# A change to a kernel

A Trainium2 kernel in raw Bass. Each change is traced through the code before it is run; then its result is given, and at the end why.

## The inputs

From the reference program:

~~~python
D_MODEL = 1024
BATCH = 1
SEQ = 512
DEPTH = 1
N_HEADS_A = 8
HEAD_DIM = 64
N_KV_GROUPS = 2
Q_PER_GROUP = N_HEADS_A // N_KV_GROUPS
D_ATTN = N_HEADS_A * HEAD_DIM
D_KV = N_KV_GROUPS * HEAD_DIM
CMP_BLOCK = 32
CMP_STRIDE = 16
CMP_HIDDEN = 256
SLC_BLOCK = 64
N_SELECT = 16
N_LOCAL = 2
WINDOW = 512
Q_CHUNK = 128
ATTN_SCALE = HEAD_DIM ** -0.5
NEG = -1e30
FORCE_SCORE = 1e4
D_RNN = D_MODEL
N_RNN_BLOCKS = 16
RNN_BLOCK = D_RNN // N_RNN_BLOCKS
CONV_WIDTH = 4
LRU_C = 8.0
D_FF = 4 * D_MODEL
EPS = 1e-6
IN_SIZES = (D_ATTN, D_KV, D_KV, D_KV, D_KV, D_KV, D_KV, N_HEADS_A * 3, D_RNN, D_RNN, D_MODEL, D_MODEL)
IN_SPLITS = tuple(int(v) for v in np.cumsum(IN_SIZES)[:-1])
D_IN = int(sum(IN_SIZES))
FOURIER_WIDTH = D_MODEL // 2
FOURIER_GROUPS = 4
FOURIER_GROUP_CH = FOURIER_WIDTH // FOURIER_GROUPS
SSM_WIDTH = D_MODEL // 2
SSM_GROUP_CH = 16
SSM_GROUPS = SSM_WIDTH // SSM_GROUP_CH
SSM_STATE = 64
DT_MIN = 1e-3
DT_MAX = 1e-1
N_BRANCHES = 2
MOE_GROUPS = 8
def setup_inputs(seed=0):
    out = dict(first_inputs(seed))
    for name, value in second_inputs(seed + 1).items():
        if name != "x":
            out[name + "_2"] = value
    return out
def setup_inputs(seed=0):
    import zlib
    import numpy as np
    out = dict(_drawn_inputs(seed))
    spreads = {}
    factors = {'norm1_w': 3.29,
     'cmp_pos_k': 8.0,
     'lru_b_a': 8.0,
     'lru_b_i': 8.0,
     'mix_norm_g_2': 3.502,
     'ssm_A_re_2': 8.0,
     'ffn_norm_g_2': 3.037,
     'router_group_b_2': 4.107,
     'router_expert_b_2': 6.521,
     'final_norm_g_2': 2.838}
    for name, (base, spread) in spreads.items():
        noise = np.random.default_rng([zlib.crc32(name.encode()), seed]).standard_normal(out[name].shape)
        drawn = base * np.exp(spread * noise) if base else spread * noise
        out[name] = __import__('jax').numpy.asarray(drawn.astype(out[name].dtype))
    for name, factor in factors.items():
        out[name] = (out[name] * factor).astype(out[name].dtype)
    return out
~~~

## The kernel

This version passes the check below. Parts that the changes do not touch are left out, as marked.

~~~python
import math
from contextlib import ExitStack
import numpy as np
import concourse.bass as bass
from concourse import mybir
F32 = mybir.dt.float32
I32 = mybir.dt.int32
U32 = mybir.dt.uint32
ACT = mybir.ActivationFunctionType
ALU = mybir.AluOpType
AX = mybir.AxisListType
P = 128
# ... lines 13 to 60 left out
        before = self.taken[b]
# ... lines 62 to 65 left out
    def ap(self, *name):
        b = self.at[name][0]
        return self.ps[:, 512 * b:512 * b + 512]
# ... lines 69 to 71 left out
    def free(self, *name):
        b, _, _, n = self.at[name]
        return self.s_free[b], n
# ... lines 75 to 85 left out
        self.before = {}
        self.ended = {}
        n = {}
        latest = {}
        for name, slot in plan:
# ... lines 91 to 103 left out
def program(nc, A, out):
    with ExitStack() as ctx:
# ... lines 106 to 108 left out
        def S(name):
            if name not in sems:
                sems[name] = ctx.enter_context(nc.semaphore(name))
            return sems[name]
        def dram(n, shape):
            return nc.dram_tensor(n, shape, F32).ap()
# ... lines 115 to 117 left out
        yo_d = dram("yo_d", (512, 512))
# ... lines 119 to 126 left out
        X = al(4, 1024)
# ... lines 128 to 132 left out
        H = al(8, 512)
# ... lines 134 to 181 left out
        halfb, sp, nab, z2, m4sp = small(16), small(8), small(8), small(8), small(8)
# ... lines 183 to 221 left out
        U = view(zone, 14336, 32, 64)
        Sp = view(zone, 16384, 2, 32, 64)
        Vf = view(WR[2], 0, 4, 4, 256)
        YS = view(zone, 4096, 32, 64)
        yT = view(zone, 0, 4, 512)
# ... lines 227 to 283 left out
        W = Slots(plan)
        tokens = ck("tok").rearrange("p (a b) -> p a b", a=2)
        EW = [A[n].rearrange("e (p t) n -> e p (t n)", p=P) for n in ("eg", "eu", "ed")]
        def loaded(*name):
            slot, n = W.at[name]
            return S(f"w{slot}"), n
        def slot(*name):
            return SLOT[W.at[name][0]]
        T = Psum(PS, [S(f"full{b}") for b in range(8)], [S(f"free{b}") for b in range(8)])
        def open_tile(pe, name, b, shares=1, table=T):
            b, before = table.new(name, b, shares)
            if before:
                pe.wait_ge(table.s_free[b], before)
            return PS[:, 512 * b:512 * b + 512]
        def tensor_program(pe):
            def chain(out, pieces, name, table=T):
                for k, (lhsT, rhs) in enumerate(pieces):
                    ins = pe.matmul(out, lhsT, rhs, start=k == 0, stop=k == len(pieces) - 1)
                ins.then_inc(table.f(*name), 1)
            def turned(n, i, src, banks):
                for h in range(2):
                    o = open_tile(pe, ("T", n, i, h), banks[h])
# ... lines 306 to 324 left out
            def dense(tile, name, m, b, shares=1):
                o = open_tile(pe, tile, b, shares)
                if m % 4 == 0:
                    pe.wait_ge(*loaded(name, m // 4))
# ... lines 329 to 347 left out
            pe.wait_ge(*loaded("winF", 0))
# ... lines 349 to 354 left out
            pe.wait_ge(*loaded("winN", 0))
# ... lines 356 to 360 left out
            def dense_steps(tile, name, m):
                o = open_tile(pe, tile, next_bank())
                pe.wait_ge(*loaded(name, m // 4))
# ... lines 364 to 394 left out
            def compress():
                for kv in range(2):
                    yield 1
                    w1 = view(slot("cw1", kv), 0, 16, 256)
                    pe.wait_ge(*loaded("cw1", kv))
# ... lines 400 to 495 left out
            def any_bank():
                ring[0] += 1
                return (ring[0] - 1) % 8
            pe.wait_ge(*loaded("mya", 0))
# ... lines 500 to 505 left out
            for m in range(8):
                w, at_ = slot("myr", m // 4), 1024 * (m % 4)
                o = open_tile(pe, ("yr", m), any_bank())
                pe.wait_ge(*loaded("myr", m // 4))
# ... lines 510 to 513 left out
            for i in range(4):
                for nh in range(2):
                    o = open_tile(pe, ("wo1", i, nh), nh)
                    if i == 0:
                        pe.wait_ge(*loaded("wo1", nh))
                    for k in range(8):
                        if i and nh == 0 and k == 4:
                            pe.wait_ge(*T.free("wo1", i - 1, 0))
                            pe.wait_ge(*T.free("wo1", i - 1, 1))
                            turned(1, i - 1, X, (2, 3))
                        ins = pe.matmul(o, MG1[:, k, 128 * i:128 * i + 128], wo[nh][:, k, :], start=k == 0, stop=k == 7)
                    ins.then_inc(T.f("wo1", i, nh), 1)
            for nh in range(2):
                W.ended[("wo1", nh)] = ("wo1", 3, nh)
            ring[0] = 4
            pe.wait_ge(*loaded("m1", 0))
            half_tile(1, ("m1", 0), "m1", 0, 0, any_bank())
            for nh in range(2):
                pe.wait_ge(*T.free("wo1", 3, nh))
            turned(1, 3, X, (2, 3))
            half_tile(1, ("m1", 1), "m1", 1, 0, any_bank())
            half_tile(1, ("m1", 0), "m1", 0, 1)
            half_tile(1, ("m1", 1), "m1", 1, 1)
            def mlp_in():
                yield 2
                for m in range(2, 32):
                    dense(("m1", m), "m1", m, any_bank())
                    yield 1
            def ssm():
                yield from pause(8)
                flat = BB.rearrange("p a b c -> p a (b c)")
                for c in range(8):
                    mb = MB2[c % 2]
                    o1 = open_tile(pe, ("mb", c, 0), any_bank())
                    o2_ = open_tile(pe, ("mb", c, 1), any_bank())
# ... lines 549 to 557 left out
                    for q in range(4):
                        gg = 4 * c + q
                        o = open_tile(pe, ("z", gg), any_bank())
                        cols = slice(16 * gg, 16 * gg + 16)
# ... lines 562 to 577 left out
            for s_ in range(7):
                pe.wait_ge(*loaded("m2", s_))
                w = view(slot("m2", s_), 0, 4, 1024)
# ... lines 581 to 589 left out
                W.ended[("m2", s_)] = s_
# ... lines 591 to 593 left out
            pe.wait_ge(*loaded("m2", 7))
            pe.wait_ge(S("ht"), 32)
            w = view(slot("m2", 7), 0, 4, 1024)
# ... lines 597 to 604 left out
            W.ended[("m2", 7)] = 7
            mix_norm(1)
            ring[0] = 0
            pe.wait_ge(*loaded("z2", 0))
            half_tile(2, ("z2", 0), "z2", 0, 0, any_bank())
            mix_norm(2)
            half_tile(2, ("z2", 1), "z2", 1, 0, any_bank())
            half_tile(2, ("z2", 2), "z2", 2, 0, any_bank())
            mix_norm(3)
            half_tile(2, ("z2", 3), "z2", 3, 0, any_bank())
            for m in range(4):
                half_tile(2, ("z2", m), "z2", m, 1)
            for m in range(4, 8):
                dense(("z2", m), "z2", m, any_bank())
            for ri, name in enumerate(("mbr", "mbi")):
                w = view(slot(name, 0), 0, 32, 128)
                pe.wait_ge(*loaded(name, 0))
                pe.wait_ge(S("u2"), 128)
                for g8 in range(4):
                    o = open_tile(pe, ("v", ri, g8), any_bank(), 2)
                    for q in range(8):
                        g = 8 * g8 + q
                        ins = pe.matmul(o[:, 64 * q:64 * q + 64], w[:, g, :], U[:, g, :], start=True, stop=True)
                    ins.then_inc(T.f("v", ri, g8), 1)
                W.ended[(name, 0)] = ("v", ri, 3)
            for m in range(4, 8):
                pe.wait_ge(*T.free("z2", m))
            for i in range(4):
                for gp in range(2):
                    o = open_tile(pe, ("vf", i, gp), any_bank())
                    for q in range(2):
                        ins = pe.matmul(o[:, 256 * q:256 * q + 256], ufT[:, 2 * gp + q, 128 * i:128 * i + 128], ck("cs"), start=True, stop=True)
                    ins.then_inc(T.f("vf", i, gp), 1)
# ... lines 638 to 687 stand in the diff
            for m in range(4):
# ... lines 689 to 700 stand in the diff
            pe.wait_ge(*loaded("wo2", 1))
            wo = [view(slot("wo2", nh), 0, 8, 512) for nh in range(2)]
            rw = RW.rearrange("p (a b) -> p a b", a=8)
            def project(i, nh, ks):
# ... lines 705 to 712 left out
            def turn(i, nh):
                pe.wait_ge(*T.free("wo2", i, nh))
                for part in ((0,), (1, 2))[nh]:
                    o = open_tile(pe, ("xr2", i, part), (2, 3, 7)[part])
                    for n, k in enumerate(TURNS[part]):
                        ins = pe.transpose(o[:, 128 * n:128 * n + 128], X[:, i, 128 * k:128 * k + 128], ident)
                    ins.then_inc(T.f("xr2", i, part), 1)
            def logits(i, nh):
# ... lines 721 to 723 left out
                for part in ((0,), (1, 2))[nh]:
                    pe.wait_ge(*T.free("xr2", i, part))
                for k in range(4 * nh, 4 * nh + 4):
                    ins = pe.matmul(T.ap("lg", i)[:, 0:72], H[:, k, 128 * i:128 * i + 128], rw[:, k, :], start=k == 0, stop=k == 7)
# ... lines 728 to 779 left out
            W.ended[("wo2", 0)] = ("wo2", 3, 0)
            W.ended[("wo2", 1)] = ("wo2", 3, 1)
# ... lines 782 to 796 left out
            for q in range(PAIRS):
                pe_pair(pe, T, q, lambda n: loaded("ex", 6 * q + n), lambda n: slot("ex", 6 * q + n), any_bank, ("gather", q % 2, 16 * ((q + 1) // 2)))
                if q == 0:
                    o = open_tile(pe, ("wtab",), any_bank())
# ... lines 801 to 804 left out
                for n in range(6):
                    W.ended[("ex", 6 * q + n)] = (("g", q), ("g", q), ("u", q), ("u", q), ("d", q, 1), ("d", q, 1))[n]
            pe_spread(pe, PAIRS - 1, any_bank)
# ... lines 808 to 814 left out
        def pe_spread(pe, q, bank):
# ... lines 816 to 818 left out
            for i in range(4):
                for nh in range(2):
                    o = open_tile(pe, ("sp", q, i, nh), bank())
                    pe.matmul(o, OH[q - WIDE][:, i, :], YE[:, 512 * nh:512 * nh + 512], start=True, stop=True).then_inc(T.f("sp", q, i, nh), 1)
        def pe_pair(pe, table, q, ready, weight, bank, gathered):
            x = XT
            if table is R_pair or q:
                g = XG[gathered[1]].rearrange("p (b a) -> p b a", b=8)
                pe.wait_ge(S(f"{gathered[0]}{gathered[1]}"), gathered[2])
                for hf in range(2):
                    o = open_tile(pe, ("xt", q, hf), bank(), 1, table)
# ... lines 830 to 832 left out
            for mat, name in enumerate(("g", "u")):
                o = open_tile(pe, (name, q), bank(), 1, table)
# ... lines 835 to 847 left out
            o = open_tile(pe, ("at", q), bank(), 1, table)
# ... lines 849 to 854 left out
            if q == PAIRS - 1:
                both = [open_tile(pe, ("d", q, nh), bank(), 1, table) for nh in range(2)]
# ... lines 857 to 868 left out
            for nh in range(2):
                o = open_tile(pe, ("d", q, nh), bank(), 1, table)
# ... lines 871 to 877 left out
        PTN = [(q, kb) for q, (i, jp, ty) in enumerate(QUADS) for kb in range(i + 1)]
        PTC = {t: c for c, t in enumerate(PTN)}
        def scalar_program(act):
            def square(src, scratch, total, sem):
                act.activation(scratch, src, ACT.Square, scale=1.0 / 32, accum_out=total).then_inc(S(sem), 1)
            def turn_out(n, i, gain):
                act.wait_ge(*T.full("T", n, i, 1))
                for k in range(4):
                    ins = act.activation(H[:, 4 + k, 128 * i:128 * i + 128], T.ap("T", n, i, 1)[:, 128 * k:128 * k + 128], ACT.Copy,
                                         scale=gain[:, 4 + k:5 + k])
                ins.then_inc(T.s("T", n, i, 1), 1)
            def copy(name, dst, src=None):
                act.wait_ge(*T.full(*name))
# ... lines 891 to 900 stand in the diff
                if i == 2:
                    act.wait_ge(S("const"), 32)
                if i > 1:
                    turn_out(0, i - 2, sm("n1"))
            turn_out(0, 2, sm("n1"))
            turn_out(0, 3, sm("n1"))
            for c in range(2):
                act.dma_start(y_d[512 * c:512 * c + 512, :], A["x"]).then_inc(S("y_init"), 16)
            act.wait_ge(S("lam"), 1)
            act.activation(lam_e, nab, ACT.Tanh, scale=1.0 / 16).then_inc(S("lam_tanh"), 1)
            for m in (0, 2):
                copy(("q", m), qT[:, m, :])
            copy(("k", 0), kT[:, 0, :])
            for m in range(4):
                copy(("kc", m), KC[m // 2][0:64, m % 2, :], T.ap("kc", m)[0:64, :])
# ... lines 916 to 924 left out
            def recurrent():
                for half in range(2):
                    for q in range(5):
                        if q < 4:
# ... lines 929 to 932 left out
                            copy(("xr", m), XR[m % 2][:, 3:515])
# ... lines 934 to 987 left out
            def cmp_scores():
                for i in range(4):
                    for h in range(2):
# ... lines 991 to 995 left out
                        if h == 0:
                            copy(("ct", i, 0), PCT[0:31, :, 128 * i:128 * i + 128],
                                 T.ap("ct", i, 0)[0:31, :].rearrange("p (a b) -> p a b", a=4))
            def attention():
# ... lines 1000 to 1011 left out
                for q, (i, jp, ty) in enumerate(QUADS):
# ... lines 1013 to 1017 left out
                    for kb in range(i + 1):
                        c = PTC[(q, kb)]
                        if c % 2 == 0:
                            if c > 1:
                                act.wait_ge(S("pv"), c - 1)
                            copy(("pt", c), PTR[0])
                        yield 1
                        if more and kb == 0:
                            scores(2 * q + 3)
                        yield 1
            def attention_branch():
                yield from compress()
                yield from cmp_scores()
# ... lines 1031 to 1037 stand in the diff
                    act.wait_ge(*T.free("wo1", i, nh))
                square(X[:, i, :], used[:, i, :], norm_v[1][:, i:i + 1], "norm_sq")
                if i:
                    turn_out(1, i - 1, sm("n2"))
            turn_out(1, 3, sm("n2"))
# ... lines 1043 to 1049 left out
            def ssm():
                act.wait_ge(*T.full("wo1", 3, 1))
                act.dma_start(BB.rearrange("p a b c -> p (a b c)"), A["bb"]).then_inc(S("bc"), 16)
                act.dma_start(CC.rearrange("p a b c -> p (a b c)"), A["cc"]).then_inc(S("bc"), 16)
# ... lines 1054 to 1061 left out
                for c in range(8):
                    td, mb, gs, st = TD2[c % 2], MB2[c % 2], slice(4 * c, 4 * c + 4), S(f"st{c % 2}")
# ... lines 1064 to 1069 left out
                    for n in range(2):
                        copy(("mb", c, n), td[:, n, :])
                    act.wait_ge(*T.free("mb", c, 0))
                    act.dma_start(mbr_d[:, gs, :], four(td[:, 0, :])).then_inc(st, 16)
                    act.wait_ge(*T.free("mb", c, 1))
                    act.dma_start(mbi_d[:, gs, :], four(td[:, 1, :])).then_inc(st, 16)
                    act.wait_ge(S("mcm"), c + 1)
                    act.dma_start(mcr_d[:, gs, :], four(mb[:, 0, :])).then_inc(st, 16)
                    act.dma_start(mci_d[:, gs, :], four(mb[:, 1, :])).then_inc(st, 16)
# ... lines 1079 to 1081 left out
                    for q in range(4):
                        gg = 4 * c + q
                        copy(("z", gg), Zt[0:16, 272 * q:272 * q + 272], T.ap("z", gg)[0:16, 0:272])
# ... lines 1085 to 1088 left out
                    act.dma_start(z_d[:, gs, :], Zt[0:16, :].rearrange("p (a b) -> p a b", a=4)).then_inc(st, 16)
                    yield
            weave(mlp_in(), ssm())
            def row_load(name):
                act.dma_start(row, A[name].partition_broadcast(P)).then_inc(S("row"), 16)
# ... lines 1094 to 1097 left out
            def sums(i):
                for nh in range(2):
                    act.wait_ge(*T.free("m2", i, nh))
                    square(X[:, i, 512 * nh:512 * nh + 512], XN[:, i, 512 * nh:512 * nh + 512], half_v[:, 2 * i + nh:2 * i + nh + 1], "half_sq")
# ... lines 1102 to 1104 left out
            def sum_b(i):
                act.wait_ge(S("xb"), i + 1)
                square(X[:, i, :], XN[:, i, :], norm_v[2][:, i:i + 1], "norm_sq")
# ... lines 1108 to 1131 left out
            act.dma_start(RW, A["rw"]).then_inc(S("rw"), 16)
            act.dma_start(RB, A["rb"].partition_broadcast(P)).then_inc(S("rw"), 16)
# ... lines 1134 to 1139 left out
            act.dma_start(u_d.rearrange("(m p) t -> p m t", p=P), usT).then_inc(S("u"), 16)
            act.wait_ge(S("u"), 16)
            uv = u_d.rearrange("(g c) (j k) -> j c g k", c=16, j=8)
            for j in range(8):
                act.dma_start(U[16 * j:16 * j + 16, :, :], uv[j]).then_inc(S("u2"), 16)
            for m in (4, 6):
                copy(("z2", m), ufT[:, m - 4, :])
            for ri in range(2):
                for g8 in range(4):
                    copy(("v", ri, g8), Vp[0:64, ri, 8 * g8:8 * g8 + 8, :],
                         T.ap("v", ri, g8).rearrange("p (a b) -> p a b", a=8)[0:64])
            act.wait_ge(S("m2w"), 7)
            for i in range(4):
                for gp in range(2):
                    copy(("vf", i, gp), Vf[:, i, 2 * gp:2 * gp + 2, :], T.ap("vf", i, gp).rearrange("p (a b) -> p a b", a=2))
# ... lines 1155 to 1169 stand in the diff
                act.wait_ge(S("y_poly"), m + 1)
                act.activation(TM2[m], TM2[m], ACT.Tanh, scale=GELU).then_inc(S("y_tanh"), 1)
            for m in range(4):
                act.wait_ge(*T.full("glu", m))
                act.activation(TM2[m], T.ap("glu", m), ACT.Tanh, scale=0.5).then_inc(T.s("glu", m), 1)
            for m in range(8):
                for n in range(2):
                    act.wait_ge(*T.full("mg2", m, n))
                    if m > 1:
                        act.wait_ge(S("mg2"), m - 1)
                    else:
                        act.wait_ge(S("yglu"), 4)
                    act.activation(TM2[2 * (m % 2) + n], T.ap("mg2", m, n), ACT.Tanh, scale=0.5).then_inc(T.s("mg2", m, n), 1)
            act.activation(norm_w[:, 4:5], ident[:, 0:1], ACT.Sqrt)
            for i in range(4):
                def half_square(nh):
                    act.wait_ge(*T.free("wo2", i, nh))
                    act.activation(squared[nh], X[:, i, 512 * nh:512 * nh + 512], ACT.Square, scale=1.0 / 32,
                                   accum_out=half_v[:, 2 * i + nh:2 * i + nh + 1]).then_inc(S("half_sq"), 1)
                half_square(0)
                copy(("xr2", i, 0), H[:, 0:4, 128 * i:128 * i + 128], T.ap("xr2", i, 0).rearrange("p (a b) -> p a b", a=4))
                half_square(1)
                copy(("xr2", i, 2), H[:, 6:8, 128 * i:128 * i + 128], T.ap("xr2", i, 2)[:, 0:256].rearrange("p (a b) -> p a b", a=2))
# ... lines 1193 to 1195 left out
                act.activation(Z[:, i, :].rearrange("p (b a) -> p b a", b=8), X[:, i, :].rearrange("p (a b) -> p b a", b=8),
# ... lines 1197 to 1220 left out
        def act_end(act):
            act.activation(s5, s5, ACT.Sqrt, scale=0.0)
            for i in range(4):
                act.wait_ge(S("xadd"), 2 * i + 2)
                act.activation(Z[:, i, :], X[:, i, :], ACT.Square, accum_out=v5[:, i:i + 1]).then_inc(S("l_sq"), 1)
            act.wait_ge(S("l_var"), 1)
            act.activation(s5, v5, ACT.Sqrt).then_inc(S("l_root"), 1)
        def vector_program(dve):
# ... lines 1229 to 1241 left out
            def turn_out(n, i, gain):
                dve.wait_ge(*T.full("T", n, i, 0))
                dve.tensor_tensor(H[:, 0:4, 128 * i:128 * i + 128], T.ap("T", n, i, 0).rearrange("p (a b) -> p a b", a=4),
                                  bc(gain[:, 0:4], 2, 128), ALU.mult).then_inc(T.s("T", n, i, 0), 1)
            def copy(name, dst, src=None):
                dve.wait_ge(*T.full(*name))
                dve.tensor_copy(dst, T.ap(*name) if src is None else src).then_inc(T.s(*name), 1)
            for i in range(4):
# ... lines 1250 to 1255 left out
                dve.tensor_scalar(XN[:, i, :], X[:, i, :], r, None, ALU.mult).then_inc(S("xn"), 1)
# ... lines 1257 to 1349 left out
            def compress():
                for kv in range(2):
# ... lines 1352 to 1371 left out
                    if kv == 0:
                        copy(("cmp", 0), kcT, T.ap("cmp", 0)[:, 0:31])
# ... lines 1374 to 1378 left out
            def cmp_scores():
                for i in range(4):
                    for h in range(2):
# ... lines 1382 to 1389 left out
                        after(own(dve.tensor_reduce(st, s3, op=ALU.max, axis=AX.X)))
# ... lines 1391 to 1393 left out
                        after(own(dve.tensor_reduce(st, s3, op=ALU.add, axis=AX.X)))
# ... lines 1395 to 1402 left out
                        if h == 1:
                            copy(("ct", i, 1), PCT[32:63, :, 128 * i:128 * i + 128],
                                 T.ap("ct", i, 1)[0:31, :].rearrange("p (a b) -> p a b", a=4))
            def attention():
                def scores(u):
# ... lines 1408 to 1416 left out
                    after(own(dve.tensor_reduce(mx, both[:, :, 0:nk], op=ALU.max, axis=AX.X)))
# ... lines 1418 to 1432 left out
                for q, (i, jp, ty) in enumerate(QUADS):
# ... lines 1434 to 1437 left out
                    for kb in range(i + 1):
                        c = PTC[(q, kb)]
                        if c % 2 == 1:
                            if c > 1:
                                dve.wait_ge(S("pv"), c - 1)
                            copy(("pt", c), PTR[1])
# ... lines 1444 to 1448 left out
                    if q % 4 == 3:
                        copy(("o", i), attnT[:, :, 128 * i:128 * i + 128], T.ap("o", i).rearrange("p (a b) -> p a b", a=4))
# ... lines 1451 to 1453 left out
                yield from attention()
            weave(attention_branch(), recurrent())
            for n, name in enumerate(("ya", "yr")):
                for m in range(8):
                    g = GT[n][:, m, :]
# ... lines 1459 to 1465 stand in the diff
                    dve.wait_ge(*T.full("wo1", i, nh))
                    dve.scalar_tensor_tensor(xs, T.ap("wo1", i, nh), 0.5, xs, ALU.mult, ALU.add).then_inc(T.s("wo1", i, nh), 1)
                if i:
                    turn_out(1, i - 1, sm("n2"))
# ... lines 1470 to 1514 left out
            lo, hi = slice(0, 64), slice(64, 128)
# ... lines 1516 to 1552 left out
            for ri in range(2):
                own(dve.tensor_copy(BZ[0:64, ri, :], flat[0:64, ri, :]))
                after(own(dve.tensor_copy(BZ[64:128, 2 + ri, :], flat[64:128, ri, :])))
# ... lines 1556 to 1560 left out
            def outer(pw, mat, c, mr, mi):
                gs = slice(4 * c, 4 * c + 4)
                p0 = bc(pw[:, 0, gs, :], 3, 16)
                m0, m1 = bc(mat[:, 0, gs, :], 2, 8), bc(mat[:, 1, gs, :], 2, 8)
# ... lines 1565 to 1608 left out
            def add_m2(i):
                for nh in range(2):
                    xs = X[:, i, 512 * nh:512 * nh + 512]
                    dve.wait_ge(*T.full("m2", i, nh))
                    dve.scalar_tensor_tensor(xs, T.ap("m2", i, nh), norm_r[1][:, i:i + 1], xs, ALU.mult, ALU.add).then_inc(T.s("m2", i, nh), 1)
            def final_norm(i):
# ... lines 1615 to 1621 left out
                dve.scalar_tensor_tensor(X[:, i, :], X[:, i, :], r, row, ALU.mult, ALU.mult).then_inc(S("xb"), 1)
            def mix_norm(i):
# ... lines 1624 to 1630 left out
                dve.tensor_scalar(XN[:, i, :], X[:, i, :], r, None, ALU.mult).then_inc(S("xn"), 1)
# ... lines 1632 to 1651 left out
            for m in (5, 7):
                copy(("z2", m), ufT[:, m - 4, :])
            after(own(dve.tensor_copy(RHO, bc(RHO8, 2, 64))))
            after(own(dve.memset(RHO[:, :, 0], 0.0)))
            for ri in range(2):
                for g8 in range(4):
                    copy(("v", ri, g8), Vp[64:128, ri, 8 * g8:8 * g8 + 8, :],
                         T.ap("v", ri, g8).rearrange("p (a b) -> p a b", a=8)[64:128, :, ::-1])
            for ri in range(2):
                for g8 in range(4):
                    dve.wait_ge(*T.free("v", ri, g8))
# ... lines 1663 to 1665 left out
            gr_, gi_ = Sp[:, 0], Sp[:, 1]
# ... lines 1667 to 1679 left out
            f_, b_ = slice(0, 64), slice(64, 128)
            dve.wait_ge(S("sp_zero"), 2)
            dve.tensor_tensor(gr_[f_, :, 1:64], vr[f_, :, 0:63], vi[f_, :, 0:63], ALU.subtract).then_inc(S("sp"), 1)
            dve.tensor_tensor(gr_[b_, :, 62::-1], vr[b_, :, 0:63], vi[b_, :, 0:63], ALU.subtract).then_inc(S("sp"), 1)
# ... lines 1684 to 1686 left out
            dve.tensor_tensor(gi_[f_, :, 1:64], vr[f_, :, 0:63], vi[f_, :, 0:63], ALU.add).then_inc(S("sp"), 1)
            dve.tensor_tensor(gi_[b_, :, 62::-1], vr[b_, :, 0:63], vi[b_, :, 0:63], ALU.add).then_inc(S("sp"), 1)
            dve.wait_ge(S("sp"), 4)
            for g8 in (1, 3):
                copy(("ys", g8), YS[:, 8 * g8:8 * g8 + 8, :], T.ap("ys", g8).rearrange("p (a b) -> p a b", a=8))
# ... lines 1692 to 1700 stand in the diff
                dve.tensor_tensor(b1, b1, y, ALU.mult).then_inc(S("y_poly"), 1)
                dve.wait_ge(S("y_tanh"), m + 1)
                after(ts(b1, b1, 1.0, 0.5, ALU.add, ALU.mult))
                dve.tensor_tensor(y, b1, y, ALU.mult).then_inc(S("ygelu"), 1)
            for m in range(4):
# ... lines 1706 to 1708 left out
                dve.tensor_tensor(yG[:, m, :].rearrange("p (k j) -> p j k", j=8), b1.rearrange("p (j k) -> p j k", j=8),
                                  yT[:, m, :].rearrange("p (j k) -> p j k", j=8), ALU.mult).then_inc(S("yglu"), 1)
            for m in range(8):
                for n in range(2):
                    x = TM2[2 * (m % 2) + n]
                    dve.wait_ge(*T.free("mg2", m, n))
                    dve.wait_ge(*T.full("mg2", m, 2 + n))
                    dve.scalar_tensor_tensor(x, x, 1.0, T.ap("mg2", m, 2 + n), ALU.add, ALU.mult).then_inc(T.s("mg2", m, 2 + n), 1)
                for n in range(2):
                    dve.wait_ge(*T.free("mg2", m, 2 + n))
                dve.tensor_tensor(MG2[:, m, :], TM2[2 * (m % 2)], TM2[2 * (m % 2) + 1], ALU.add).then_inc(S("mg2"), 1)
# ... lines 1720 to 1725 left out
            def add_rows(i, nh):
                xs = X[:, i, 512 * nh:512 * nh + 512]
# ... lines 1728 to 1742 left out
            def half_turn(i):
                dve.wait_ge(*T.full("xr2", i, 1))
                dve.tensor_copy(H[:, 4:6, 128 * i:128 * i + 128],
                                T.ap("xr2", i, 1)[:, 0:256].rearrange("p (a b) -> p a b", a=2)).then_inc(T.s("xr2", i, 1), 1)
            def choose(i):
# ... lines 1748 to 1756 left out
                after(own(dve.tensor_reduce(es[:, i, :], le.rearrange("p g e -> p e g"), op=ALU.add, axis=AX.X)))
# ... lines 1758 to 1769 left out
            def place(i):
                dve.wait_ge(*T.full("rank", i))
                after(tt(rt, E[:, :, i, :], bc(T.ap("rank", i)[:, 0:64], 1, 2), ALU.mult))
                dve.tensor_reduce(RK[:, :, i], rt, op=ALU.add, axis=AX.X).then_inc(T.s("rank", i), 1)
# ... lines 1774 to 1793 left out
            def weights():
# ... lines 1795 to 1798 left out
                dve.tensor_reduce(cnt, T.ap("cnt")[:, 0:64], op=ALU.max, axis=AX.X).then_inc(T.s("cnt"), 1)
# ... lines 1800 to 1807 left out
                after(own(dve.tensor_reduce(pg, e8, op=ALU.add, axis=AX.X)))
# ... lines 1809 to 1839 left out
        def dve_comb(dve, n, done, buf, landed, count=16):
# ... lines 1841 to 1844 left out
            dve.scalar_tensor_tensor(X[:, i, :], buf, WA[:, c, i:i + 1], X[:, i, :], ALU.mult, ALU.add).then_inc(done, 1)
# ... lines 1846 to 1850 left out
                dve.tensor_tensor(xs, xs, T.ap("sp", q, i, nh), ALU.add).then_inc(S("xadd"), 1)
# ... lines 1852 to 1912 left out
        def dve_end(dve):
            dve_last(dve, Count(S("last")))
            dve.wait_ge(S("row2"), 16)
            for i in range(4):
                dve.scalar_tensor_tensor(Z[:, i, :], X[:, i, :], r5[:, i:i + 1], row2, ALU.mult, ALU.mult).then_inc(S("fin_row"), 1)
# ... lines 1918 to 1930 left out
        def gpsimd_program(pool):
# ... lines 1932 to 1948 left out
            def ssm():
                turn = [0]
                def outer(pw, mat, c):
                    gs = slice(4 * c, 4 * c + 4)
                    p1 = bc(pw[:, 1, gs, :], 3, 16)
                    for n in (1, 0):
# ... lines 1955 to 1957 left out
                        pool.tensor_tensor(T2.rearrange("p (a b c) -> p a b c", a=4, b=8), p1, bc(mat[:, n, gs, :], 2, 8),
# ... lines 1959 to 1978 left out
            pool.memset(Sp[0:64, :, :, 0], 0.0).then_inc(S("sp_zero"), 1)
            pool.memset(Sp[64:128, :, :, 63], 0.0).then_inc(S("sp_zero"), 1)
            pool.wait_ge(S("mg2"), 8)
# ... lines 1982 to 2029 left out
        def sync_program(sp):
            def load(name, src, n=4096):
                s, v = loaded(*name)
                before = W.before[name]
                if before is not None:
                    end = W.ended[before]
# ... lines 2036 to 2039 left out
                    else:
                        sp.wait_ge(*T.full("m2", 3, 1))
                sp.dma_start(slot(*name)[:, 0:n], src).then_inc(s, 16)
            def fours(name, g, total):
# ... lines 2044 to 2050 stand in the diff
            block(2)
            block(3)
            sp.dma_start(slot("winF", 0)[:, 2048:4096], A["winF"][:, 2048:4096]).then_inc(loaded("winF", 0)[0], 16)
            for g in range(1, 3):
                fours("winF", g, 26)
            load(("winN", 0), A["winN"], 8 * 280)
            for kv in range(2):
                load(("cw1", kv), A["cw1"][:, kv, :])
            sp.wait_ge(S("xn"), 4)
            sp.dma_start(LRU, A["lru"]).then_inc(S("lru"), 16)
# ... lines 2061 to 2063 left out
            load(("mya", 0), A["mya"])
            for g in range(2):
                load(("myr", g), A["myr"][:, 4096 * g:4096 * g + 4096])
            for nh in range(2):
                load(("wo1", nh), A["wo1"][:, 4096 * nh:4096 * nh + 4096])
# ... lines 2069 to 2072 left out
            for g in range(8):
                load(("m2", g), A["m2"][:, 4096 * g:4096 * g + 4096])
# ... lines 2075 to 2079 left out
            load(("dft", 0), A["dft"])
            load(("mbr", 0), mbr_d.rearrange("p a b -> p (a b)"))
            load(("mbi", 0), mbi_d.rearrange("p a b -> p (a b)"))
            sp.wait_ge(*T.full(*W.ended[W.before[("z", 0)]]))
            for ji in range(8):
                sp.dma_start(slot("z", 0)[16 * ji:16 * ji + 16, :].rearrange("p (a b) -> p a b", a=32),
                             z_d[:, :, 16 * (8 - ji):16 * (8 - ji) + 128]).then_inc(loaded("z", 0)[0], 16)
            for hf in range(2):
                sp.wait_ge(*T.full(*W.ended[W.before[("mc", hf)]]))
                for n, src in enumerate((mcr_d, mci_d)):
                    sp.dma_start(slot("mc", hf)[:, 2048 * n:2048 * n + 2048],
                                 src[:, 16 * hf:16 * hf + 16, :].rearrange("p a b -> p (a b)")).then_inc(loaded("mc", hf)[0], 16)
# ... lines 2092 to 2101 stand in the diff
            for n in range(6 * PAIRS):
                q, k = n // 6, n % 6
                if n == 0:
                    sp.wait_ge(S("sp"), 4)
                if n == 3:
                    sp.wait_ge(*T.full("mg2", 7, 2))
# ... lines 2108 to 2116 left out
            for e in range(2):
                sp.wait_ge(*T.full(*W.ended[W.before[("ex", 6 * PAIRS - 4 + e)]]))
            for k in range(4):
                for e in range(2):
                    sp.dma_start(slot("ex", 6 * PAIRS - 4 + e)[:, 1024 * k:1024 * k + 1024],
                                 EW[1][2 * PAIRS - 2 + e][:, 1024 * k:1024 * k + 1024]).then_inc(S(f"up{k}"), 16)
            for e in range(2):
                sp.wait_ge(*T.full(*W.ended[W.before[("ex", 6 * PAIRS - 2 + e)]]))
            for k in range(4):
                for e in range(2):
                    sp.dma_start(slot("ex", 6 * PAIRS - 2 + e)[:, 1024 * k:1024 * k + 1024],
                                 EW[2][2 * PAIRS - 2 + e][:, 1024 * k:1024 * k + 1024]).then_inc(S(f"last{k}"), 16)
            sp.wait_ge(*T.full("g", PAIRS - 1))
            sp.dma_start(row2, A["fn2"].partition_broadcast(P)).then_inc(S("row2"), 16)
# ... lines 2131 to 2143 left out
        def pe_round(pe, q):
            banks = [0]
            def bank():
                banks[0] += 1
                return banks[0] - 1
            pe_pair(pe, R_pair, 0, lambda n: (S(f"w{n}"), 16), lambda n: SLOT[n], bank, ("rgather", 0, 16))
# ... lines 2150 to 2202 left out
        with nc.Block() as block:
# ... lines 2204 to 2208 left out
            def _(act):
                scalar_program(act)
                more_rounds(act, "A", act_more, act_round)
# ... lines 2212 to 2328 left out
_INS = ["x", "sm", "ck", "rw", "rb", "winF", "winN", "lru", "cw1", "mgg", "mya", "myr", "wo1", "m1", "m2", "fn1", "bb", "cc", "z2", "dft", "glu",
        "mg2", "wo2", "fn2", "eg", "eu", "ed"]
def kernel(**inputs):
# ... lines 2332 to 2335 left out
    A = {n: nc.dram_tensor("in_" + n, arrays[n].shape, F32, kind="ExternalInput").ap() for n in _INS}
# ... lines 2337 to 2340 left out
~~~

## The check

Each version is built for the chip and then run in the instruction-level simulator with its race detector on. The run must end, and the outputs must be finite and agree with the reference within bounds. A version can fail by a data race, a semaphore race, a deadlock, NaN or inf, wrong values, a read of memory that it has not written, or a refusal by the build. The simulator fills memory that was never written with NaN and refuses most reads of bytes that still belong to an earlier tile. The race detector takes semaphore waits and drains, with what follows from them, as order. Queue order serves between TensorE's matmuls and transposes, except in the row-tile case below; on another engine it does not order a compute instruction's write after an earlier compute instruction's read, whatever the distance. It also counts as data races, when nothing orders them, two engines on one PSUM bank and 32-partition quadrant, reads included; two matmuls from different row tiles of one tiling mode into one bank and quadrant; and two Pool instructions in which different Q7 cores both read or both write the same 16 partitions, the cores being counted from each operand's start partition. A wait on an engine's compute instruction covers its earlier compute instructions. Most reads of SBUF or PSUM bytes last written under another tensor's name are refused, padding included.

## Change 1, to the kernel above

~~~diff
--- before.py
+++ after.py
@@ -638,50 +638,62 @@
             for i in range(4):
                 for gp in range(2):
                     pe.wait_ge(*T.free("vf", i, gp))
+            def within(g8):
+                open_tile(pe, ("ys", g8), 4 + g8)
+                for q in range(8):
+                    g = 8 * g8 + q
+                    pe.matmul(T.ap("ys", g8)[:, 64 * q:64 * q + 64], slot("z", 0)[:, 128 * g:128 * g + 128], U[:, g, :],
+                              start=q == 0, stop=False)
             pe.wait_ge(*loaded("dft", 0))
             cf = view(slot("dft", 0), 0, 2, 4, 512)
             for g in range(4):
-                o = open_tile(pe, ("yf", g), any_bank())
+                if g == 1:
+                    pe.wait_ge(*loaded("z", 0))
+                if g == 3:
+                    within(2)
+                if g:
+                    within(g if g == 3 else g - 1)
+                o = open_tile(pe, ("yf", g), g)
                 chain(o, [(Vf[:, k % 4, g, 128 * (k // 4):128 * (k // 4) + 128], cf[:, k // 4, k % 4, :]) for k in range(8)], ("yf", g))
-            W.ended[("dft", 0)] = ("yf", 3)
-            pe.wait_ge(S("sp"), 4)
-            for g8 in range(4):
-                o = open_tile(pe, ("ys", g8), any_bank())
-                if g8 == 0:
-                    pe.wait_ge(*loaded("z", 0))
+            W.ended[("dft", 0)] = W.ended[("z", 0)] = ("yf", 3)
+            def borders(g8):
                 if g8 % 2 == 0:
                     pe.wait_ge(*loaded("mc", g8 // 2))
                 for q in range(8):
                     g = 8 * g8 + q
-                    wz, wm = slot("z", 0), slot("mc", g // 16)
-                    d = 128 * (g % 16)
-                    for k, (lhsT, rhs) in enumerate(((wz[:, 128 * g:128 * g + 128], U[:, g, :]), (wm[:, d:d + 128], Sp[:, 0, g, :]),
-                                                     (wm[:, 2048 + d:2048 + d + 128], Sp[:, 1, g, :]))):
-                        ins = pe.matmul(o[:, 64 * q:64 * q + 64], lhsT, rhs, start=k == 0, stop=k == 2)
+                    wm, d = slot("mc", g // 16), 128 * (g % 16)
+                    for ri in range(2):
+                        ins = pe.matmul(T.ap("ys", g8)[:, 64 * q:64 * q + 64], wm[:, 2048 * ri + d:2048 * ri + d + 128], Sp[:, ri, g, :],
+                                        start=False, stop=q == 7 and ri == 1)
                 ins.then_inc(T.f("ys", g8), 1)
-            W.ended[("z", 0)] = W.ended[("mc", 1)] = ("ys", 3)
-            W.ended[("mc", 0)] = ("ys", 1)
-            for g in range(4):
-                pe.wait_ge(*T.free("yf", g))
-            def gate_tiles(m, bank):
+            def gate_tile(m, n, b):
                 pe.wait_ge(*loaded("mg2", m))
+                w, at_ = slot("mg2", m), 1024 * n
+                o = open_tile(pe, ("mg2", m, n), b)
+                chain(o, [(w[:, at_ + 128 * k:at_ + 128 * k + 128], H[:, k, :]) for k in range(8)], ("mg2", m, n))
+            def fourier_tile(m, b):
                 w = slot("mg2", m)
-                for n, at_ in enumerate((0, 1024)):
-                    o = open_tile(pe, ("mg2", m, n), bank())
-                    chain(o, [(w[:, at_ + 128 * k:at_ + 128 * k + 128], H[:, k, :]) for k in range(8)], ("mg2", m, n))
-                o = open_tile(pe, ("mg2", m, 2), bank())
+                o = open_tile(pe, ("mg2", m, 2), b)
                 chain(o, [(w[:, 2048 + 128 * k:2176 + 128 * k], yfT[:, k, :]) for k in range(4)], ("mg2", m, 2))
             def state_tile(m, b):
                 w = slot("mg2", m)
                 o = open_tile(pe, ("mg2", m, 3), b)
                 chain(o, [(w[:, 2560 + 128 * k:2688 + 128 * k], yG[:, k, :]) for k in range(4)], ("mg2", m, 3))
                 W.ended[("mg2", m)] = ("mg2", m, 3)
-            early = [0]
-            def early_bank():
-                early[0] += 1
-                return early[0] - 1
-            gate_tiles(0, early_bank)
-            gate_tiles(1, early_bank)
+            pe.wait_ge(S("sp"), 4)
+            borders(0)
+            borders(1)
+            W.ended[("mc", 0)] = ("ys", 1)
+            for g in range(4):
+                pe.wait_ge(*T.free("yf", g))
+            gate_tile(0, 0, 0)
+            borders(2)
+            gate_tile(0, 1, 1)
+            borders(3)
+            W.ended[("mc", 1)] = ("ys", 3)
+            fourier_tile(0, 2)
+            gate_tile(1, 0, 3)
+            gate_tile(1, 1, 4)
             pe.wait_ge(S("ygelu"), 4)
             pe.wait_ge(*loaded("glu", 0))
             wg_ = view(slot("glu", 0), 0, 4, 4, 128)
@@ -689,12 +701,15 @@
                 o = open_tile(pe, ("glu", m), 6 + m % 2)
                 chain(o, [(wg_[:, m, k, :], yT[:, k, :]) for k in range(4)], ("glu", m))
             W.ended[("glu", 0)] = ("glu", 3)
+            fourier_tile(1, 5)
             pe.wait_ge(S("yglu"), 4)
             state_tile(0, 6)
             state_tile(1, 7)
             ring[0] = 0
             for m in range(2, 8):
-                gate_tiles(m, any_bank)
+                gate_tile(m, 0, any_bank())
+                gate_tile(m, 1, any_bank())
+                fourier_tile(m, any_bank())
                 state_tile(m, any_bank())
             pe.wait_ge(S("mg2"), 8)
             pe.wait_ge(*loaded("wo2", 0))
@@ -891,10 +906,10 @@
                 act.activation(dst, T.ap(*name) if src is None else src, ACT.Copy).then_inc(T.s(*name), 1)
             act.dma_start(SMt, A["sm"]).then_inc(S("const"), 16)
             act.dma_start(CKt, A["ck"]).then_inc(S("const"), 16)
-            act.wait_ge(S("x0"), 16)
+            act.wait_ge(S("part0"), 16)
             act.activation(norm_w[:, 0:1], X[:, 0, 0:1], ACT.Sqrt, scale=0.0)
             for i in range(4):
-                act.wait_ge(S(f"x{i}"), 16)
+                act.wait_ge(S(f"part{i}"), 16)
                 square(X[:, i, :], XN[:, i, :], norm_v[0][:, i:i + 1], "norm_sq")
                 act.wait_ge(S("norm_var"), i + 1)
                 act.activation(norm_s[0][:, i:i + 1], norm_v[0][:, i:i + 1], ACT.Sqrt).then_inc(S("norm_root"), 1)
@@ -1031,7 +1046,7 @@
                 yield from attention()
             weave(attention_branch(), recurrent())
             act.wait_ge(S("rnn"), 8)
-            act.dma_start(X, A["x"].rearrange("(i p) d -> p i d", p=P)).then_inc(S("x0"), 16)
+            act.dma_start(X, A["x"].rearrange("(i p) d -> p i d", p=P)).then_inc(S("part0"), 16)
             used = view(zone, 4096, 4, 1024)
             for i in range(4):
                 for nh in range(2):
@@ -1155,15 +1170,14 @@
             for g in range(4):
                 copy(("yf", g), yfT[:, g, :])
             act.wait_ge(S("sp"), 4)
-            for g8 in (0, 2):
-                copy(("ys", g8), YS[:, 8 * g8:8 * g8 + 8, :], T.ap("ys", g8).rearrange("p (a b) -> p a b", a=8))
+            yv = yo_d.rearrange("(g c) (j k) -> j c g k", c=16, j=8)
             for g8 in range(4):
+                gs = slice(8 * g8, 8 * g8 + 8)
+                if g8 % 2 == 0:
+                    copy(("ys", g8), YS[:, gs, :], T.ap("ys", g8).rearrange("p (a b) -> p a b", a=8))
                 act.wait_ge(*T.free("ys", g8))
-            yv = yo_d.rearrange("(g c) (j k) -> j c g k", c=16, j=8)
-            for j in range(8):
-                act.dma_start(yv[j], YS[16 * j:16 * j + 16, :, :]).then_inc(S("y1"), 16)
-            act.wait_ge(S("y1"), 128)
-            act.dma_start(yT, yo_d.rearrange("(m p) t -> p m t", p=P)).then_inc(S("y2"), 16)
+                for j in range(8):
+                    act.dma_start(yv[j][:, gs, :], YS[16 * j:16 * j + 16, gs, :]).then_inc(S(f"part{g8}"), 16)
             for m in range(4):
                 act.wait_ge(S("yskip"), m + 1)
                 act.activation(TM2[m], yT[:, m, :], ACT.Square).then_inc(S("y_sq"), 1)
@@ -1459,7 +1473,7 @@
                     dve.wait_ge(*T.free("gate", 2 * m + n))
                     dve.wait_ge(*T.full(name, m))
                     dve.scalar_tensor_tensor(g, g, 1.0, T.ap(name, m), ALU.add, ALU.mult).then_inc(T.s(name, m), 1)
-            dve.wait_ge(S("x0"), 32)
+            dve.wait_ge(S("part0"), 32)
             for i in range(4):
                 for nh in range(2):
                     xs = X[:, i, 512 * nh:512 * nh + 512]
@@ -1692,9 +1706,9 @@
             dve.wait_ge(S("rw"), 32)
             rw3 = RW.rearrange("p (a b) -> p a b", a=8)
             dve.tensor_tensor(rw3, rw3, bc(ck("gf"), 2, 72), ALU.mult).then_inc(S("rwg"), 1)
-            dve.wait_ge(S("y2"), 16)
             for m in range(4):
                 y, b1 = yT[:, m, :], TM2[m]
+                dve.wait_ge(S("y2"), 16 * m + 16)
                 dve.scalar_tensor_tensor(y, usT[:, m, :], sm("dsk")[:, m:m + 1], y, ALU.mult, ALU.add).then_inc(S("yskip"), 1)
                 dve.wait_ge(S("y_sq"), m + 1)
                 after(ts(b1, b1, 0.044715, 1.0, ALU.mult, ALU.add))
@@ -2044,7 +2058,7 @@
                 n = 1024 * min(4, total - 4 * g)
                 load((name, g), A[name][:, 4096 * g:4096 * g + n], n)
             def block(i):
-                sp.dma_start(X[:, i, :], A["x"][128 * i:128 * i + 128, :]).then_inc(S(f"x{i}"), 16)
+                sp.dma_start(X[:, i, :], A["x"][128 * i:128 * i + 128, :]).then_inc(S(f"part{i}"), 16)
             block(0)
             block(1)
             sp.dma_start(slot("winF", 0)[:, 0:2048], A["winF"][:, 0:2048]).then_inc(S("wfirst"), 16)
@@ -2092,10 +2106,20 @@
             def mixing(m):
                 load(("mg2", m), A["mg2"][:, 3072 * m:3072 * m + 3072], 3072)
             sp.wait_ge(*T.full("yf", 3))
+            def turned_y(m):
+                sp.wait_ge(S(f"part{m}"), (32 if m == 0 else 16) + 128)
+                if m:
+                    sp.wait_ge(S("y2"), 16 * m)
+                sp.dma_start(yT[:, m, :], yo_d[128 * m:128 * m + 128, :]).then_inc(S("y2"), 16)
             mixing(0)
             mixing(1)
+            turned_y(0)
             load(("glu", 0), A["glu"], 2048)
-            for m in range(2, 8):
+            turned_y(1)
+            turned_y(2)
+            mixing(2)
+            turned_y(3)
+            for m in range(3, 8):
                 mixing(m)
             for nh in range(2):
                 load(("wo2", nh), A["wo2"][:, 4096 * nh:4096 * nh + 4096])
~~~

### Trace

1. The hunks in order.
- PE: new `within(g8)` puts the `z` matmuls into banks 4 to 7, woven with the `yf` tiles, which now sit in banks 0 to 3. `borders(g8)` adds the two `mc` products. `gate_tiles` is split into `gate_tile` and `fourier_tile`, and `W.ended[("z", 0)]` becomes `("yf", 3)`.
- PE: `fourier_tile(1, 5)` moves behind `glu`, and the loop for m = 2 to 7 calls the split functions.
- ACT, DVE, SP: `x0`..`x3` become `part0`..`part3`.
- ACT: the `YS` to `yo_d` stores are split by g8, 8 DMAs each, on `part{g8}`. `y1` and the ACT load of `yT` go.
- DVE: the wait on `y2` moves into the loop as `16 * m + 16`.
- SP: `turned_y(m)` loads `yT[:, m, :]`, placed among the `mg2` and `glu` loads.

2. Bank assignment and reuse. Before this code `ring[0] = 0`. `z2` takes 8 tiles, `v` takes 8 and `vf` takes 8, so the `vf` tiles fill banks 0 to 7, and PE waits for every `T.free("vf", i, gp)`. For g = 0, `yf 0` goes to bank 0. For g = 1, `within(0)` opens bank 4 and `yf 1` bank 1. For g = 2, `within(1)` opens 5 and `yf 2` takes 2. For g = 3, `within(2)` opens 6, `within(3)` opens 7 and `yf 3` takes 3. Each g8 is opened exactly once, in a bank whose reader has finished.

3. Does the accumulation survive the new flags? In `within`, q = 0 has `start=True` and q = 1 to 7 have `start=False`. The Trainium skill's PSUM page says that the first flag clears the written bits of the whole bank in the quadrants written, and that a matmul without it overwrites where the bit is clear. The operand `slot("z", 0)[:, 128 * g:128 * g + 128]` has 128 columns, so all four quadrants are cleared. Column ranges 64q to 64q+63 are disjoint, so q = 1 to 7 overwrite and set their bits. `borders` then uses `start=False` on both products, which adds. No other start touches banks 4 to 7 before `borders`: the `yf` chains use 0 to 3, and `gate_tile(0, 0, 0)`, `gate_tile(0, 1, 1)` use 0 and 1. The sum is z*U + mc0*Sp0 + mc1*Sp1, as before.

4. Full counts. `within` has no increment. `borders` increments `T.f("ys", g8)` once, on its last matmul. A wait on it covers the earlier PE instructions, so ACT and DVE read a finished bank. The range `2048 * ri + d` with d at most 1920 ends at 4096, inside the slot.

5. Are the inputs of `within` ready? `U` was awaited by `pe.wait_ge(S("u2"), 128)` in the `mbr` loop. `z` is awaited at g = 1, before `within(0)`. `Sp` is read only after `pe.wait_ge(S("sp"), 4)`; its zero borders precede, because DVE waits for `sp_zero` 2 before the `sp` increments. `mc` is awaited at g8 = 0 and 2.

6. Release of `z`. The last `z` read is in `within(3)`, issued before the `yf 3` chain. Matmuls complete in program order, so `T.full("yf", 3)` covers it. `mc 0` ends at `ys 1` and `mc 1` at `ys 3`, both set after the last read.

7. Can the earlier wait for `z` deadlock? PE now waits for it before `yf 3`. That would close a cycle only if the slot of `z` came from `dft`. SP issues `dft`, `mbr`, `mbi`, `z`, `mc` in that order. The plan is left out, so this cannot be settled from print. A pool that reuses slots oldest first gives `z` an earlier one (`z2`), and nothing printed suggests `dft`.

8. The same question for `gate_tile(0, 0, 0)` before `borders(2)`. It needs `mg2 0`, which must not wait for `ys 3`. SP holds `mixing(0)` behind `T.full("yf", 3)`, the release of `Vf`, `dft` and now `z`. Which slot it takes is also in the plan. The `yf` tiles are copied by ACT before ACT waits on anything from `ys`, so `T.free("yf", g)` arrives.

9. SP queue by hand: `mixing(0)`, `mixing(1)`, `turned_y(0)`, `glu`, `turned_y(1)`, `turned_y(2)`, `mixing(2)`, `turned_y(3)`, `mixing(3..7)`. `turned_y(0)` needs `ys 0` stored, hence `borders(0)`, whose `mc 0` is earlier in the queue. `turned_y(2)` and `(3)` need `borders(2)` and `(3)`, which need `mg2 0` only. PE's `glu` tiles need `ygelu` 4, hence `turned_y(3)`; nothing printed before it in SP needs `glu` tiles. `mixing(2)` would hang only if its slot were that of `mg2 0`, `mg2 1` or `glu`; the slots of `z`, `mc` and `dft` come free earlier. No printed cycle.

10. PE banks afterwards: `fourier_tile(0, 2)` and `gate_tile(1, 0, 3)` wait for `yf 2` and `yf 3`; `gate_tile(1, 1, 4)` for `ys 0`; `glu` uses 6, 7, 6, 7 behind `ys 2` and `ys 3`; `fourier_tile(1, 5)` follows `ys 1`; the state tiles use 6 and 7. These are the earlier `mg2` banks 0 to 7 again, so the loop from `ring[0] = 0` finds the same occupants. `yfT` is complete after the `yf` free waits.

11. Semaphore `part0`: block 16, reload of `X` 32, then 8 × 16 = 128, total 160. The wait `32 + 128` matches. `part1..3`: 16 + 128 = 144, as waited. Each is a full total, so partial DMA completions cannot meet it. Can the stores meet DVE's wait for 32? They follow `ys` results, which depend on the `X` update behind that wait, so no.

12. Semaphore `y2`: `turned_y(1)` waits for 16 before issuing, `(2)` for 32, `(3)` for 48. Only one load is in flight at a time, so DVE's waits 16, 32, 48, 64 each name one load.

13. Shapes and DRAM. `yv[j][:, gs, :]` is (16, 8, 64), as is `YS[16 * j:16 * j + 16, gs, :]`. Groups 8g8 to 8g8+7 times 16 channels are rows 128·g8 to 128·g8+127, exactly what `turned_y(g8)` reads. ACT waits for `T.free("ys", g8)` before each set, covering DVE's odd copies and its own even ones.

14. Is `yT` (zone 0 to 2047) free when SP writes it earlier than before? `part0` at 160 implies ACT has passed `sp` 4, so DVE's reads of `vr`, `vi` are over, and PE has finished `yf` and `ys 0`. What is still running uses, besides weights, `YS` (4096 to 6143), `Sp` (16384 up), `H` and `yfT`. DVE works on `yT[:, m, :]` only after load m, while SP writes m + 1, so these are disjoint.

15. The removed `y1` wait. ACT may now write `TM2[0]` while the stores of `YS` for g8 = 1 to 3 are still reading. That matters only if `TM2` overlaps `YS`; its definition is left out. PE and DVE are done with `ys` by then, through the free waits. Everything after `ygelu` 4 has all four parts complete.

16. Weighing: arithmetic, flags, counts and row ranges close. The riskiest new access is `borders` adding to banks opened by `within`; `start=q == 0` together with separate banks 0 to 3 for `yf` closes it. The remaining risk is in the unprinted plan (a deadlock) and in the place of `TM2` (a race). The forecast is a pass.

Verdict before the run: it passes the check (chance of passing: 80 in 100).

### Result

The version passed the check. It also gave the right result on a Trainium2 chip.

## Why change 1 passed

A near version failed with a semaphore race:

~~~text
SemaphoreRace: SP (I-11382) waits for semaphore $205 y1 >= 128, which can be met by Activation (I-7087) (incremented it to 16), Activation (I-7088) (incremented it to 32), Activation (I-7089) (incremented it to 48), Activation (I-7090) (incremented it to 64), Activation (I-7091) (incremented it to 80), Activation (I-7092) (incremented it to 96), Activation (I-7093) (incremented it to 112), Activation (I-7094) (incremented it to 128) and also by Activation (I-7096) (incremented it to 144), Activation (I-7097) (incremented it to 160), Activation (I-7098) (incremented it to 176), Activation (I-7099) (incremented it to 192), Activation (I-7100) (incremented it to 208), Activation (I-7101) (incre [cut]
~~~

From that version to this one (the hunks that bear on the fault; 2 others are left out):

~~~diff
--- before.py
+++ after.py
@@ -1047,5 +1047,5 @@
             weave(attention_branch(), recurrent())
             act.wait_ge(S("rnn"), 8)
-            act.dma_start(X, A["x"].rearrange("(i p) d -> p i d", p=P)).then_inc(S("x0"), 16)
+            act.dma_start(X, A["x"].rearrange("(i p) d -> p i d", p=P)).then_inc(S("part0"), 16)
             used = view(zone, 4096, 4, 1024)
             for i in range(4):
@@ -1178,5 +1178,5 @@
                 act.wait_ge(*T.free("ys", g8))
                 for j in range(8):
-                    act.dma_start(yv[j][:, gs, :], YS[16 * j:16 * j + 16, gs, :]).then_inc(S("y1"), 16)
+                    act.dma_start(yv[j][:, gs, :], YS[16 * j:16 * j + 16, gs, :]).then_inc(S(f"part{g8}"), 16)
             for m in range(4):
                 act.wait_ge(S("yskip"), m + 1)
@@ -2059,5 +2059,5 @@
                 load((name, g), A[name][:, 4096 * g:4096 * g + n], n)
             def block(i):
-                sp.dma_start(X[:, i, :], A["x"][128 * i:128 * i + 128, :]).then_inc(S(f"x{i}"), 16)
+                sp.dma_start(X[:, i, :], A["x"][128 * i:128 * i + 128, :]).then_inc(S(f"part{i}"), 16)
             block(0)
             block(1)
@@ -2108,5 +2108,5 @@
             sp.wait_ge(*T.full("yf", 3))
             def turned_y(m):
-                sp.wait_ge(S("y1"), 128 * (m + 1))
+                sp.wait_ge(S(f"part{m}"), (32 if m == 0 else 16) + 128)
                 if m:
                     sp.wait_ge(S("y2"), 16 * m)
~~~

The split of the `YS` stores could most easily have broken at the wait that releases each quarter of `yo_d`. ACT issues 32 stores, 8 per `g8`, without waiting for any to land. SP reads rows `128 * m` onward as soon as quarter m is there. The passing line is `sp.wait_ge(S(f"part{m}"), (32 if m == 0 else 16) + 128)`, paired with `.then_inc(S(f"part{g8}"), 16)`. For m = 0 the count is 16 (`block(0)`) + 16 (reload of `X`) + 8 × 16 = 160. For m = 1 to 3 it is 16 + 128 = 144. Each value is that semaphore's full total, so only the right quarter's stores can complete it.

The near version put all 32 stores on `y1` and waited for `128 * (m + 1)`. The message says that `y1 >= 128` can be met by I-7087 to I-7094, likely the eight stores of `g8 = 0`, and also by I-7096 onward, likely those of `g8 = 1`. Nothing orders the second set after the wait or after the first set's increments, so later stores can supply part of the 128 while a store of quarter 0 is still in flight.

The rule stands in the message and in the Trainium skill's page on DMA, which asks for one semaphore per in-flight slot because two DMAs in flight can fill each other's count.

The trace in hindsight. The forecast was right. Step 11 decided it: totals of 160 and 144, each waited for in full. It did not say that one shared semaphore would fail.

Step 9 is false in "which need `mg2 0` only": `borders(2)` also waits for `mc 1`, by `pe.wait_ge(*loaded("mc", g8 // 2))` with g8 = 2. That load stands earlier in SP's queue, so the conclusion holds.

Steps 7, 8 and 9 rested on the left-out plan, and step 7 guessed a slot for `z`. Step 15 rested on the left-out place of `TM2`. The pass settles the checker's side of these doubts: no deadlock, and no race between `TM2` and the `YS` stores. The correct chip run fits but does not prove the absence of that race.

To carry over. When a batch of DMAs is split so that a consumer can start on each part, check that each wait equals everything its semaphore can have received by then, earlier uses included, apart from increments ordered after the counted ones. A running threshold on one semaphore fails while later parts may be in flight whose increments are ordered neither after the wait nor after the increments it counts.
